# A change to a kernel

A Trainium2 kernel in raw Bass. Each change is traced through the code before it is run; then its result is given, and at the end why.

## The inputs

From the reference program:

~~~python
D_MODEL = 2048
BATCH = 1
SEQ = 256
DEPTH = 1
D_MIX = D_MODEL
D_LRU = D_MIX // 2
D_RET = D_MIX - D_LRU
LRU_BLOCKS = 8
LRU_BLOCK_W = D_LRU // LRU_BLOCKS
CONV_W = 4
LRU_C = 8.0
RET_HEADS = 8
RET_HD = D_RET // RET_HEADS
CHUNK = 128
ROPE_BASE = 10000.0
D_FF = ((8 * D_MODEL + 3 * 256 - 1) // (3 * 256)) * 256
EPS = 1e-6
SPLITS = (D_LRU, 2 * D_LRU, 2 * D_LRU + D_RET, 2 * D_LRU + 2 * D_RET, 2 * D_LRU + 3 * D_RET)
D_IN = 2 * D_LRU + 4 * D_RET
GRID_W = 64
CTX_LEN = 256
D_SGU = D_MODEL // 4
SGU_HEADS = 4
SGU_HD = D_SGU // SGU_HEADS
SGU_CHUNK = 128
D_MLSTM = D_MODEL // 2
MLSTM_HEADS = 4
MLSTM_HD = D_MLSTM // MLSTM_HEADS
MLSTM_CHUNK = 128
QK_CONV = 3
D_POOL = D_MODEL // 4
POOL_WINDOWS = (2, 4, 8, 16)
POOL_GC = D_POOL // len(POOL_WINDOWS)
N_GATES = 2 * 2 * MLSTM_HEADS
OFF_U = 0
OFF_V = OFF_U + D_SGU
OFF_P = OFF_V + D_SGU
OFF_Q = OFF_P + D_POOL
OFF_O = OFF_Q + D_MLSTM
OFF_K = OFF_O + D_MLSTM
OFF_VM = OFF_K + D_MLSTM
OFF_G = OFF_VM + D_MLSTM
def setup_inputs(seed=0):
    out = dict(first_inputs(seed))
    for name, value in second_inputs(seed + 1).items():
        if name != "x":
            out[name + "_2"] = value
    return out
def setup_inputs(seed=0):
    import zlib
    import numpy as np
    out = dict(_drawn_inputs(seed))
    spreads = {}
    factors = {'ln1_w': 2.794,
     'conv_b': 3.105,
     'gate_a_b': 64.0,
     'gate_x_b': 55.733,
     'ret_gn_w': 6.287,
     'ln2_w': 3.99,
     'final_norm_w': 2.784,
     'ctx_2': 4.078,
     'c_ctx_2': 4.571,
     'ada_b_2': 2.953,
     'norm_mix_2': 4.089,
     'norm_ffn_2': 18.908,
     'sgu_norm_2': 8.0,
     'sgu_b_2': 4.675,
     'mlstm_norm_2': 42.419,
     'pool_scale_2': 3.384,
     'qk_conv_2': 3.285}
    for name, (base, spread) in spreads.items():
        noise = np.random.default_rng([zlib.crc32(name.encode()), seed]).standard_normal(out[name].shape)
        drawn = base * np.exp(spread * noise) if base else spread * noise
        out[name] = __import__('jax').numpy.asarray(drawn.astype(out[name].dtype))
    for name, factor in factors.items():
        out[name] = (out[name] * factor).astype(out[name].dtype)
    return out
~~~

## The kernel

This version passes the check below. Parts that the changes do not touch are left out, as marked.

~~~python
from contextlib import ExitStack
from itertools import chain
import numpy as np
import concourse.bass as bass
from concourse import mybir
ALU = mybir.AluOpType
ACT = mybir.ActivationFunctionType
AX = mybir.AxisListType
F32 = mybir.dt.float32
F32R = mybir.dt.float32r
U32 = mybir.dt.uint32
I32 = mybir.dt.int32
P = 128
NB = 2
T = NB * P
D = 2048
KT = D // P
EPS = 1e-6
CW = 512
CK = 4
CPT = KT // CK
SLOTS_W = 4
LEAD = 2
D_LRU = 1024
LB = D_LRU // P
CONV_W = 4
LRU_C = 8.0
HEADS = 8
W_IN_TILES = 6144 // CW
W_IN_HEAD = 2
D_FF = 5632
FT = D_FF // CW
# ... lines 33 to 38 left out
MD = 256
# ... lines 40 to 62 left out
ADA_ROWS = 6 * D // P
ADA_SLOTS = 3
NORMS = 6
OUT_TILES = D // CW
# ... lines 67 to 78 stand in the diff
D_END = D_STEP + len(ADA_STEP) * ADA_LOOPS
ADA_DOTS = D_END + len(ADA_END)
def used_by(plan, m):
    return max(p for p, (k, _) in enumerate(plan) if k == m) + 1
# ... lines 83 to 89 stand in the diff
def ada_slot(c):
    return (c + 1) % ADA_SLOTS
def ada_loads(c):
    return (c + 1) // ADA_SLOTS + (1 if ada_slot(c) else 0)
S_IN = 0
S_OUT = S_IN + W_IN_TILES * CPT
S_FFN = S_OUT + OUT_TILES * CPT
S_STEP = S_FFN + len(FF_FIRST)
S_END = S_STEP + ADA_LOOPS * len(FF_STEP)
# ... lines 99 to 104 left out
Q_IN = 0
Q_OUT = Q_IN + W_IN_TILES
# ... lines 107 to 111 left out
COL, NCOL = {}, 0
# ... lines 113 to 116 left out
    COL[_name] = (NCOL, _w)
# ... lines 118 to 120 left out
def pause(slots):
    for _ in range(slots):
        yield
# ... lines 124 to 135 left out
def build(nc, a, out):
    with ExitStack() as ctx:
        sems = {}
        def sem(name):
            if name not in sems:
                sems[name] = ctx.enter_context(nc.semaphore(name))
            return sems[name]
        class Chain:
            def __init__(self, eng, name):
                self.eng, self.sem, self.n = eng, sem(name), 0
            def mark(self, ins):
                self.n += 1
                ins.then_inc(self.sem, 1)
# ... lines 149 to 161 left out
        def view(name, where, off, shape, dt=F32):
            return nc.alloc_sbuf_tensor_at(name, [P] + shape, dt, offset=arena_at + 4 * (region[where] + off))
        ident = view("ident", "ident", 0, [P])
        cols = view("cols", "cols", 0, [512])
        modt = view("modt", "modt", 0, [6 * KT, 2])
        X = view("X", "X", 0, [NB, D])
        UH = view("UH", "UH", 0, [KT, T], F32R)
        UL = view("UL", "UL", 0, [KT, T], F32R)
# ... lines 170 to 172 left out
        psum = ctx.enter_context(nc.psum_tensor("bank", [P, 8, CW], F32))
        bank = [psum[:, i, :] for i in range(8)]
        ACC = [bank[0:2], bank[2:4]]
        DB = bank[4:8]
        ALLB = DB + bank[0:4]
        small_at = [0]
        def tiny(name, shape, dt=F32):
# ... lines 180 to 184 left out
        def col(name, j=0, n=1, rows=P):
            o, w = COL[name]
            assert j + n <= w
            return cols[0:rows, o + j:o + j + n]
# ... lines 189 to 191 left out
        rinv = tiny("rinv", [NB])
# ... lines 193 to 196 left out
        lam_t = [tiny(f"lam_t{i}", [LB]) for i in range(5)]
        p_col = tiny("p_col", [LB])
        n_col = tiny("n_col", [LB])
# ... lines 200 to 202 left out
        hi_ready, lo_ready, split_used = sem("hi_ready"), sem("lo_ready"), sem("split_used")
        acc_free_act, acc_free_dve = sem("acc_free_act"), sem("acc_free_dve")
        Pin = view("Pin", "P", 0, [NB, 6144])
        XN = view("XN", "TMP", 0, [NB, D])
# ... lines 207 to 219 left out
        ret_o = view("ret_o", "TMP", 4096, [NB, HEADS, P])
        ret_sq = view("ret_sq", "TMP", 0, [NB, HEADS, P])
        FH = view("FH", "P", 0, [CK, T], F32R)
# ... lines 223 to 228 stand in the diff
        ada_out = view("ada_out", "TMP", 2 * D, [D])
        def half(j):
            return lambda b: Pin[:, b // 4, 1024 * j + (b % 4) * T:1024 * j + (b % 4 + 1) * T]
        def wide(j):
            return Pin[:, :, 1024 * j:1024 * (j + 1)]
# ... lines 234 to 242 left out
        ctx_x = view("ctx_x", "P", 6144, [NB, D])
        ctx_sq = view("ctx_sq", "TMP", 0, [D])
# ... lines 245 to 252 left out
        XN2 = view("XN2", "P", 0, [NB, D])
# ... lines 254 to 309 left out
        class Stream:
            def __init__(self, s):
# ... lines 312 to 321 left out
                else:
                    self.pad, self.v1 = l_pad, l_v1
                    self.kT = lat_half(O_K)
                    self.k_raw = lambda n, b: P2[:, n, O_K + b * P:O_K + (b + 1) * P]
                    self.k_tok = lambda n, o, w: P2[:, n, O_VM + o:O_VM + o + w]
                    self.v = lambda n: P2[:, n, O_VM:O_VM + D_ML]
# ... lines 328 to 337 stand in the diff
        def scan_ap(x, d, n):
            r = x[:, d, n * P:(n + 1) * P]
            return r if d == 0 else r[:, ::-1]
        def last_of(x, d, n):
            t = (n + 1) * P - 1 if d == 0 else n * P
            return x[:, d, t:t + 1]
        def hdim(x):
            return x[:, :].unsqueeze(2)
# ... lines 346 to 354 stand in the diff
                load_chunk(s, s)
            with sp.Fori(1, NCH // SLOTS_W) as i:
                for s in range(SLOTS_W):
                    sp.wait_ge(split_used, lin(s + 1 - SLOTS_W, i, SLOTS_W))
                    load_chunk(lin(s, i, SLOTS_W), s)
            for b in range(NB):
                sp.wait_ge(sem("out_ready"), b + 1)
                sp.dma_start(out.rearrange("o (b p) d -> p (o b) d", p=P)[:, b, :], X[:, b, :]).then_inc(sem("out_stored"), 16)
            sp.wait_ge(sem("out_stored"), 16 * NB)
        @block.gpsimd
        def _(pool):
            pool.wait_ge(sem("x_landed"), 16)
# ... lines 367 to 370 left out
            pool.wait_ge(sem("y1_ready"), 2 * LB)
            pool.dma_start(c_row[:, :, :].rearrange("p r k -> p (r k)"), a["c_rows"].partition_broadcast(P)).then_inc(
                sem("c_row_landed"), 16)
            for dst, name in ((pool_t, "pool_t"), (sgu_w, "sgu_w"), (pool_w, "pool_w"), (keys, "keys"), (mask, "mask"),
                              (wg, "wg")):
                pool.dma_start(dst[tuple(slice(None) for _ in dst.shape)], a[name]).then_inc(sem("tables_landed"), 16)
# ... lines 377 to 389 stand in the diff
                    if m < ADA_SLOTS:
                        used = used_by(ADA_STEP, 9 + m - ADA_SLOTS)
                    else:
                        used = D_STEP + used_by(ADA_STEP, m - ADA_SLOTS)
                    pool.wait_ge(sem("ada_dots"), lin(used, i, len(ADA_STEP)))
                    load_ada(lin(C_STEP + m, i, 9), ada_slot(C_STEP + m))
            for m in range(len(ADA_END)):
                if m < ADA_SLOTS:
                    used = D_END - len(ADA_STEP) + used_by(ADA_STEP, 9 + m - ADA_SLOTS)
                else:
                    used = D_END + m - ADA_SLOTS + 1
                pool.wait_ge(sem("ada_dots"), used)
                load_ada(C_END + m, ada_slot(C_END + m))
            pool.wait_ge(sem("ada_dots"), ADA_DOTS)
            pool.dma_start(ctx_x[:, :, :], a["ctx"].rearrange("o (b p) d -> p (o b) d", p=P)).then_inc(
                sem("ctx_landed"), 16)
# ... lines 406 to 423 left out
        def _(pe):
# ... lines 425 to 443 left out
                        pe.wait_ge(sem("u_ready"), KT * call + CK * max(m + 1, 2))
                    products(n + m, ACC[par], m * CK, CK, i, per, UH, UL, first=m == 0, last=m == CPT - 1)
                    next(work, None)
            def linear_among(n0, q0, t0, tiles, work, call=None):
                for t in range(t0, tiles):
                    tile(n0 + CPT * t, q0 + t, (q0 + t) % 2, work=work, call=call if t == t0 else None)
                for _ in work:
                    pass
            def linear(n0, q0, tiles):
                with pe.Fori(0, tiles // 2) as i:
                    for par in range(2):
                        tile(n0 + CPT * par, q0 + par, (q0 + par) % 2, i, 2 * CPT, 2)
                if tiles % 2:
                    tile(n0 + CPT * (tiles - 1), q0 + tiles - 1, (q0 + tiles - 1) % 2)
# ... lines 458 to 464 left out
            def norm_turned(rows, call, xn):
                pe.wait_ge(sem("xn_ready"), NB * (xn_made[rows] + 1))
                turn(lambda j, m: xn[:, m % 2, (2 * j + m // 2) * P:(2 * j + m // 2 + 1) * P], ALLB, "xn_turned")
            def turn_part(r, x, banks):
                for j in range(2):
                    for m in range(4):
                        k = CK * r + 2 * j + m // 2
                        mm = pe.transpose(banks[j][:, m * P:(m + 1) * P], x[:, m % 2, k * P:(k + 1) * P], ident[:, :])
                    mm.then_inc(sem("xn_turned"), 1)
# ... lines 474 to 482 stand in the diff
                turn(lambda j, m: Pin[:, m % 2, (2 * j + m // 2) * P:(2 * j + m // 2 + 1) * P], DB, "lru_x_turned")
                yield from pause(9)
                pe.wait_ge(acc_free_act, Q_IN + 4 + 2)
                pe.wait_ge(acc_free_dve, Q_IN + 4 + 2)
                pe.wait_ge(sem("lru_x_ready"), 4)
                turn(lambda j, m: Pin[:, m % 2, 1024 + (2 * j + m // 2) * P:1024 + (2 * j + m // 2 + 1) * P], DB,
# ... lines 489 to 531 left out
                mm = pe.matmul(DB[2 + h // 4][:, (h % 4) * P:(h % 4 + 1) * P], qT(h)[:, P:T], ret_r[:, h, :],
                               start=True, stop=True)
            mm.then_inc(sem("ret_cross"), 1)
# ... lines 535 to 543 stand in the diff
                    at, k = n + p, m[kind]
                    m[kind] += 1
                    if k == 0 and kind in "gu":
                        q = Q_FFN + 2 * tile + "gu".index(kind)
# ... lines 548 to 553 stand in the diff
                            pe.wait_ge(sem("ffT_ready"), lin(CK * tile, i, CK))
                        products(at, ACC[1], k * CK, CK, i, len(FF_STEP), UH, UL, first=k == 0, last=k == CPT - 1)
                    else:
                        if k == 0:
                            pe.wait_ge(sem("ffT_ready"), lin(CK * (down + 1), i, CK))
                        pe.wait_ge(sem("down_added"), lin(2 + OUT_TILES * down + k - 1, i, OUT_TILES))
                        products(at, DB[2 * (k % 2):2 * (k % 2) + 2], 0, CK, i, len(FF_STEP), FH, FL)
                    next(work, None)
            def turn_ff(i=None, nth=0):
                pe.wait_ge(sem("ff_ready"), lin(nth + 1, i, 1))
                for j in range(2):
                    for m in range(4):
# ... lines 566 to 572 stand in the diff
                turn_ff(i, 1)
            step(FF_STEP, S_END, tile=FT - 1, down=FT - 2)
            turn_ff(nth=FT - 1)
            def ctx_turned():
                pe.wait_ge(sem("xn_ready"), NB * (xn_made[2] + 1))
                pe.wait_ge(sem("ffT_ready"), CK * FT)
                turn_part(0, ctx_x, ACC[1])
                yield
                pe.wait_ge(acc_free_act, Q_FFN + 2 + 2 * FT)
                turn_part(1, ctx_x, ACC[0])
                yield
                pe.wait_ge(sem("u_ready"), KT * 2 + CK)
# ... lines 585 to 657 left out
                        pe.wait_ge(sem("u_ready"), KT * 3 + CK * (r - 1))
# ... lines 659 to 664 left out
                pe.wait_ge(sem("u_ready"), KT * 4)
# ... lines 666 to 813 left out
        def _(act):
            seq = Chain(act, "act_chain")
            def hi(n, i=None, per=0):
                if i is None and n >= NCH:
                    return
                act.wait_ge(raw_landed[n % SLOTS_W], lin(16 * (n // SLOTS_W + 1), i, 16 * per // SLOTS_W))
                act.activation(WH[:, n % SLOTS_W, :], raw[:, n % SLOTS_W, :], ACT.Copy).then_inc(hi_ready, 1)
# ... lines 821 to 826 left out
            def linear(n0, q0, tiles, evacuate):
                pairs = tiles // 2
                last = n0 + tiles * CPT == NCH
                with act.Fori(0, pairs - last) as i:
                    for par in range(2):
                        tile(n0 + CPT * par, lambda: evacuate((q0 + par) % 2, lin(par, i, 2)), i, 2 * CPT)
                for t in range(2 * (pairs - last), tiles):
                    tile(n0 + CPT * t, lambda: evacuate((q0 + t) % 2, t))
            def linear_among(n0, q0, t0, tiles, evacuate, work):
                for t in range(t0, tiles):
                    tile(n0 + CPT * t, lambda: evacuate((q0 + t) % 2, t), work=work)
                for _ in work:
                    pass
            def to(dst, width):
                def evacuate(par, t):
                    act.activation(dst(t), ACC[par][0][:, 0:width], ACT.Copy).then_inc(acc_free_act, 1)
                return evacuate
            def nothing(par, t):
                act.sem_inc(acc_free_act, 1)
            def norm_rows(call):
                x, xn = norm_of[call]
                act.wait_ge(sem("norm_begins"), call + 1)
                act.activation(norm_sq[call][1], x[:, 1, :], ACT.Square, accum_out=ss[:, 1:2]).then_inc(sem("ss_ready"), 1)
                act.wait_ge(sem("ms_ready"), call + 1)
                act.activation(rms[:, :], ms[:, :], ACT.Sqrt).then_inc(sem("rms_ready"), 1)
                act.wait_ge(sem("rinv_ready"), call + 1)
                if xn is not None:
                    act.activation(xn[:, 1, :], x[:, 1, :], ACT.Copy, scale=rinv[:, 1:2]).then_inc(sem("xn_ready"), 1)
            def norm_turned(rows, call, scale, bias=None, normed=False):
                if not normed:
                    norm_rows(rows)
                for j in range(8):
                    act.wait_ge(sem("xn_turned"), 8 * call + j + 1)
                    for m in range(2):
                        k = 2 * j + m
                        src = ALLB[j][:, m * T:(m + 1) * T]
                        if bias is None:
                            ins = act.activation(UH[:, k, :], src, ACT.Copy, scale=scale(k))
# ... lines 865 to 870 stand in the diff
                    if j == 0:
                        act.wait_ge(split_used, used)
                    for m in range(2):
                        k = CK * r + 2 * j + m
                        src = banks[j][:, m * T:(m + 1) * T]
                        seq.mark(act.activation(UH[:, k, :], src, ACT.Identity, scale=scale(k), bias=bias(k)))
                    seq.sync()
                    for m in range(2):
                        k = CK * r + 2 * j + m
# ... lines 880 to 893 stand in the diff
                    act.wait_ge(sem("lru_x_turned"), j + 1)
                    act.activation(lru_x[:, 2 * j:2 * j + 2, CONV_W - 1:],
                                   DB[j][:, :].rearrange("p (b t) -> p b t", t=T), ACT.Copy).then_inc(sem("lru_x_ready"), 1)
# ... lines 897 to 912 left out
                act.wait_ge(sem("lam_ready"), 1)
# ... lines 914 to 939 left out
            act.activation(Pin[:, :, C_G:C_G + 1024], Pin[:, :, C_G:C_G + 1024], ACT.Silu).then_inc(sem("ret_gate"), 1)
            act.wait_ge(sem("gn_var"), 1)
            act.activation(gn[1][:, :], gn[0][:, :], ACT.Sqrt).then_inc(sem("gn_root"), 1)
            for j in range(4):
                act.wait_ge(sem("ret_turned"), j + 1)
                for m in range(2):
                    h = 2 * j + m
                    act.activation(UH[:, LB + h, :], bank[j][:, m * T:(m + 1) * T], ACT.Copy,
                                   scale=col("gnw", h)).then_inc(sem("ret_yh_ready"), 1)
            def conditions():
                yield from pause(6)
# ... lines 951 to 959 stand in the diff
                    hi(n + LEAD + p, i, len(FF_STEP))
                    next(work, None)
                    m[kind] += 1
                    if kind == "g" and m[kind] == CPT:
                        act.wait_ge(split_used, lin(n + p + 1, i, len(FF_STEP)))
# ... lines 965 to 988 stand in the diff
            def ctx_turned():
                yield
# ... lines 991 to 993 left out
            work = ctx_turned()
# ... lines 995 to 1011 left out
            def keys_back(S, banks):
                if S.lat:
                    act.wait_ge(sem("v1_ready"), 1)
                for j in range(4):
                    act.wait_ge(sem("k_back"), 4 * S.s + j + 1)
                    act.activation(S.k_tok(j // 2, (j % 2) * CW, CW), banks[j][:, :], ACT.Copy,
                                   scale=float(MD) ** -0.5).then_inc(sem("k_tok_ready"), 1)
# ... lines 1019 to 1073 left out
            def mixers():
# ... lines 1075 to 1084 left out
                for g in range(len(PW)):
                    act.wait_ge(sem("pool_y_ps"), g // 2 * 2 + 2)
                    act.activation(pool_y[:, g, :], DB[2 + g // 2][:, (g % 2) * T:(g % 2 + 1) * T], ACT.Copy,
                                   scale=col("pscale", g)).then_inc(sem("pool_y_kept"), 1)
# ... lines 1089 to 1116 left out
            for step, d, n in L.steps:
# ... lines 1118 to 1124 left out
                for h in range(MH):
# ... lines 1126 to 1130 left out
                    act.activation(ml_t[:, h % 2, :], ACC[h % 2][1][:, 0:VA], ACT.Copy,
                                   scale=co[:, 2, d, n, h:h + 1]).then_inc(sem("inter_ready"), 1)
# ... lines 1133 to 1154 left out
            act.wait_ge(sem("u_ready"), KT * 5)
# ... lines 1156 to 1210 left out
        def _(dve):
            link = Chain(dve, "dve_chain")
            def lo(n, i=None, per=0):
                if i is None and n >= NCH:
                    return
                dve.wait_ge(hi_ready, lin(n + 1, i, per))
                dve.tensor_tensor(WL[:, n % SLOTS_W, :], raw[:, n % SLOTS_W, :], WH[:, n % SLOTS_W, :].bitcast(F32),
                                  ALU.subtract).then_inc(lo_ready, 1)
# ... lines 1219 to 1224 left out
            def linear(n0, q0, tiles, evacuate):
                pairs = tiles // 2
                last = n0 + tiles * CPT == NCH
                with dve.Fori(0, pairs - last) as i:
                    for par in range(2):
                        tile(n0 + CPT * par, lambda: evacuate((q0 + par) % 2, lin(par, i, 2)), i, 2 * CPT)
                for t in range(2 * (pairs - last), tiles):
                    tile(n0 + CPT * t, lambda: evacuate((q0 + t) % 2, t))
            def linear_among(n0, q0, t0, tiles, evacuate, work):
                for t in range(t0, tiles):
                    tile(n0 + CPT * t, lambda: evacuate((q0 + t) % 2, t), work=work)
                for _ in work:
                    pass
            def to(dst, width):
                def evacuate(par, t):
                    dve.tensor_copy(dst(t), ACC[par][1][:, 0:width]).then_inc(acc_free_dve, 1)
                return evacuate
            def add_to_x(par, t):
                for b in range(NB):
                    x = X[:, b, bass.ds(t * CW, CW)]
                    ins = dve.tensor_tensor(x, ACC[par][b][:, :], x, ALU.add)
                ins.then_inc(acc_free_dve, 1)
            def norm_rows(call):
                x, xn = norm_of[call]
                dve.sem_inc(sem("norm_begins"), 1)
                link(dve.tensor_tensor_reduce(norm_sq[call][0], x[:, 0, :], x[:, 0, :], 1.0, 0.0, ALU.mult, ALU.add, ss[:, 0:1]))
                dve.wait_ge(sem("ss_ready"), call + 1)
                dve.tensor_scalar(ms[:, :], ss[:, :], 1.0 / D, EPS, ALU.mult, ALU.add).then_inc(sem("ms_ready"), 1)
                dve.wait_ge(sem("rms_ready"), call + 1)
                dve.reciprocal(rinv[:, :], rms[:, :]).then_inc(sem("rinv_ready"), 1)
# ... lines 1255 to 1260 stand in the diff
                    for m in range(2):
                        k = CK * r + 2 * j + m
                        dve.tensor_tensor(UL[:, k, :], banks[j][:, m * T:(m + 1) * T], UH[:, k, :].bitcast(F32),
                                          ALU.subtract).then_inc(sem("u_ready"), 1)
            def norm_turned(rows, call, scale, bias=None, normed=False):
                if not normed:
                    norm_rows(rows)
                for k in range(KT):
                    src = ALLB[k // 2][:, (k % 2) * T:(k % 2 + 1) * T]
                    dve.wait_ge(sem("uh_ready"), KT * call + k // 2 * 2 + 2)
                    if bias is None:
                        ins = dve.scalar_tensor_tensor(UL[:, k, :], src, scale(k), UH[:, k, :].bitcast(F32), ALU.mult,
                                                       ALU.subtract)
                    else:
                        link(dve.tensor_scalar(mod_tmp[:, k % 2, :], src, scale(k), bias(k), ALU.mult, ALU.add))
# ... lines 1276 to 1306 stand in the diff
                for j in range(4):
                    dve.wait_ge(sem("lru_x_ready"), j + 1)
                    for tap in range(CONV_W):
                        for b in (2 * j, 2 * j + 1):
                            w, x = col("conv", tap * LB + b), lru_x[:, b, tap:tap + T]
# ... lines 1312 to 1371 left out
            for j in range(4):
                dve.wait_ge(sem("ret_scores"), j + 1)
                for m in range(2):
                    h = 2 * j + m
                    ins = dve.tensor_tensor(ret_s[:, h, :, :], DB[j][:, m * T:(m + 1) * T].rearrange("p (n q) -> p n q", q=P),
# ... lines 1377 to 1409 left out
            def ada_dot(p, plan, chunk0, dots0, i=None):
# ... lines 1411 to 1413 left out
                if dots0 + p:
                    dve.wait_ge(sem("ada_dots"), lin(dots0 + p, i, len(ADA_STEP)))
                dve.tensor_tensor_reduce(ada_out[:, :], ada_w[ada_slot(c)][:, :], c_row[:, r, :], 1.0, 0.0, ALU.mult, ALU.add,
                                         ada_sum[:, p:p + 1]).then_inc(sem("ada_dots"), 1)
            def modulation(dots, made, pairs, pair0, singles, single0, i=None):
                dve.wait_ge(sem("ada_dots"), lin(dots, i, len(ADA_STEP)))
                if pairs:
                    both = modt[:, bass.ds(lin(pair0, i, 3), pairs), :]
                    s = ada_sum[:, 0:2 * pairs].rearrange("p (k r) -> p k r", r=2)
                    dve.tensor_tensor(both, s, both, ALU.add).then_inc(sem("mod_ready"), 1)
                if singles:
# ... lines 1425 to 1447 stand in the diff
                for k in range(CK):
                    dve.wait_ge(sem("ffh_ready"), lin(CK * nth + k // 2 * 2 + 2, i, CK))
                    dve.tensor_tensor(FL[:, k, :], bank[2 + k // 2][:, (k % 2) * T:(k % 2 + 1) * T],
                                      FH[:, k, :].bitcast(F32), ALU.subtract).then_inc(sem("ffT_ready"), 1)
            def add_down(n, j, i=None, per=0):
                dve.wait_ge(split_used, lin(n + 1, i, per))
                for b in range(NB):
                    x = X[:, b, j * CW:(j + 1) * CW]
                    ins = dve.tensor_tensor(x, DB[2 * (j % 2) + b][:, :], x, ALU.add)
                ins.then_inc(sem("down_added"), 1)
            def step(kinds, n, i=None, tile=0, plan=(), chunk0=0, dots0=0, work=iter(())):
                m = dict.fromkeys(kinds, 0)
                for p, kind in enumerate(kinds):
                    lo(n + LEAD + p, i, len(FF_STEP))
                    if p < len(plan):
                        ada_dot(p, plan, chunk0, dots0, i)
                    next(work, None)
                    m[kind] += 1
                    if kind == "u" and m[kind] == CPT:
                        dve.wait_ge(split_used, lin(n + p + 1, i, len(FF_STEP)))
# ... lines 1468 to 1476 stand in the diff
                modulation(D_STEP + len(ADA_STEP), 5, 3, 5, 6, 2, i)
            def ctx_rows():
                yield from pause(8)
                modulation(ADA_DOTS, 4 + 2 * ADA_LOOPS, 0, 0, 8, 2 + 6 * ADA_LOOPS)
                for r in range(2):
                    link(dve.scalar_tensor_tensor(sc_mix[:, r, :], modt[:, KT:2 * KT, r], 1.0, col("nmix", 0, KT), ALU.add,
# ... lines 1483 to 1494 stand in the diff
                for r in range(4):
                    turned_part(r, 2, CTX_BANKS[r])
                    yield
            work = ctx_turned()
            step(FF_LAST, S_LAST, work=work)
            for _ in work:
                pass
            dve.wait_ge(sem("down_added"), 2 + FT * OUT_TILES)
# ... lines 1503 to 1572 left out
            def updates(S, steps, banks=ALLB):
# ... lines 1574 to 1585 left out
                for q, (d, n, h) in enumerate(todo):
# ... lines 1587 to 1589 left out
                    for kt in range(MKT):
                        s = st[:, d, h, kt, :]
                        ins = dve.scalar_tensor_tensor(s, s, co[:, 4, d, n, h:h + 1], banks[MKT * (h % depth) + kt][:, 0:VA],
# ... lines 1593 to 1615 left out
                dve.wait_ge(sem("rinv_ready"), 4)
# ... lines 1617 to 1650 left out
            def mixers():
# ... lines 1652 to 1654 left out
                dve.wait_ge(sem("ctx_landed"), 32)
# ... lines 1656 to 1662 left out
                for b in range(NB):
                    v = P2[:, b, O_V:O_P]
                    ins = dve.scalar_tensor_tensor(v, v, rinv[:, b:b + 1], sgu_n[:, :], ALU.mult, ALU.mult)
# ... lines 1666 to 1668 left out
                for n in range(NB):
                    for h in range(SH):
                        u = P2[:, n, O_U + h * P:O_U + (h + 1) * P]
                        ins = dve.scalar_tensor_tensor(u, DB[n][:, h * P:(h + 1) * P], col("sgub", h), u, ALU.add, ALU.mult)
# ... lines 1673 to 1703 left out
            for step, d, n in L.steps:
# ... lines 1705 to 1708 left out
                for h in range(MH):
# ... lines 1710 to 1720 left out
                    else:
                        ins = dve.scalar_tensor_tensor(y, t[:, 0:MD], den[:, 1:2], y, ALU.mult, ALU.add)
# ... lines 1723 to 1756 left out
            def add_gated(par, t):
                for b in range(NB):
                    ins = dve.tensor_tensor(g_tmp[:, b, :], ACC[par][b][:, :], gb1[:, bass.ds(t * CW, CW)], ALU.mult)
# ... lines 1760 to 1902 left out
def tables():
# ... lines 1904 to 1916 left out
    for g, w in enumerate(PW):
        def box(n):
            i = np.arange(n)
            lo, hi = np.clip(i - w // 2, 0, n), np.clip(i - w // 2 + w, 0, n)
# ... lines 1921 to 1933 left out
def layout(v):
# ... lines 1935 to 1966 left out
    cols = np.zeros((P, NCOL), np.float32)
# ... lines 1968 to 1995 left out
~~~

## The check

Each version is built for the chip and then run in the instruction-level simulator with its race detector on. The run must end, and the outputs must be finite and agree with the reference within bounds. A version can fail by a data race, a semaphore race, a deadlock, NaN or inf, wrong values, a read of memory that it has not written, or a refusal by the build. The simulator fills memory that was never written with NaN and refuses most reads of bytes that still belong to an earlier tile. The race detector takes semaphore waits and drains, with what follows from them, as order. Queue order serves between TensorE's matmuls and transposes, except in the row-tile case below; on another engine it does not order a compute instruction's write after an earlier compute instruction's read, whatever the distance. It also counts as data races, when nothing orders them, two engines on one PSUM bank and 32-partition quadrant, reads included; two matmuls from different row tiles of one tiling mode into one bank and quadrant; and two Pool instructions in which different Q7 cores both read or both write the same 16 partitions, the cores being counted from each operand's start partition. A wait on an engine's compute instruction covers its earlier compute instructions. Most reads of SBUF or PSUM bytes last written under another tensor's name are refused, padding included.

## Change 1, to the kernel above

~~~diff
--- before.py
+++ after.py
@@ -67,12 +67,12 @@
 FF_FIRST = "gggguuuu"
 FF_STEP = "gggguuuudddd"
 FF_LAST = "dddd"
-ADA_OUT = ((0, 0), (0, 1), (1, 0), (1, 1))
-ADA_FIRST = ((0, 0), (0, 1), (1, 0), (1, 1), (2, 0), (2, 1), (3, 0), (4, 0))
+ADA_OUT = ((0, 0), (0, 1), (1, 0), (1, 1), (2, 0), (2, 1))
+ADA_FIRST = ((0, 0), (0, 1), (1, 0), (1, 1), (2, 0), (3, 0))
 ADA_STEP = ((0, 0), (0, 1), (1, 0), (1, 1), (2, 0), (2, 1)) + tuple((m, 0) for m in range(3, 9))
 ADA_END = tuple((m, 0) for m in range(8))
 ADA_LOOPS = FT - 2
-C_FIRST, C_STEP = 2, 7
+C_FIRST, C_STEP = 3, 7
 C_END = C_STEP + 9 * ADA_LOOPS
 D_FIRST = len(ADA_OUT)
 D_STEP = D_FIRST + len(ADA_FIRST)
@@ -83,7 +83,7 @@
 def ada_order():
     def single(k, n):
         return [2 * KT + k + j for j in range(n)]
-    order = [0, 1] + [2, 3, 4] + single(0, 2)
+    order = [0, 1, 2] + [3, 4] + single(0, 2)
     for i in range(ADA_LOOPS):
         order += [5 + 3 * i + k for k in range(3)] + single(2 + 6 * i, 6)
     return order + single(2 + 6 * ADA_LOOPS, 8)
@@ -223,6 +223,7 @@
         FL = view("FL", "P", 1024, [CK, T], F32R)
         ff_g = view("ff_g", "P", 2048, [NB, CW])
         ff = view("ff", "P", 3072, [NB, CW])
+        ff_sq = view("ff_sq", "P", 2048, [D])
         fnw = view("fnw", "P", 4096, [D])
         c_row = view("c_row", "P", 6144, [2, D])
         ada_w = [view("ada_w0", "P", 10240, [D]), view("ada_w1", "TMP", 0, [D]), view("ada_w2", "TMP", D, [D])]
@@ -328,10 +329,11 @@
                     self.A, self.lf, self.b, self.M, self.wk, self.ex = l_rows
                 self.steps = [(step, d, step if d == 0 else NB - 1 - step) for step in range(NB) for d in range(2)]
         streams = [Stream(0), Stream(1)]
-        norm_of = ((X, XN), (X, XN), (ctx_x, ctx_x), (X, None), (X, X), (X, XN2))
-        norm_sq = [(XN[:, 0, :], XN[:, 1, :])] * 2 + [(ada_out[:, :], ctx_sq[:, :])] + [(XN[:, 0, :], XN[:, 1, :])] * 2 + \
+        norm_of = ((X, None), (X, None), (ctx_x, ctx_x), (X, None), (X, X), (X, XN2))
+        norm_sq = [(XN[:, 0, :], XN[:, 1, :]), (ada_out[:, :], ff_sq[:, :])] + [(ada_out[:, :], ctx_sq[:, :])] + [(XN[:, 0, :], XN[:, 1, :])] * 2 + \
                   [(XN2[:, 0, :], XN2[:, 1, :])]
-        xn_made = [0, 1, 2, 3, 3, 4]
+        xn_made = [0, 0, 0, 1, 1, 2]
+        O_LAST = S_OUT + (OUT_TILES - 1) * CPT
         C_LAST = S_CTX + (CTX_TILES - 1) * CPT
         def span(n):
             return slice(n * P, (n + 1) * P)
@@ -346,9 +348,9 @@
         block = ctx.enter_context(nc.Block())
         @block.sync
         def _(sp):
+            sp.dma_start(ident[:, :], a["ident"]).then_inc(sem("ident_landed"), 16)
+            sp.dma_start(cols[:, 0:NCOL], a["cols"]).then_inc(sem("cols_landed"), 16)
             sp.dma_start(X[:, :, :], a["x"].rearrange("o (b p) d -> p (o b) d", p=P)).then_inc(sem("x_landed"), 16)
-            sp.dma_start(cols[:, 0:NCOL], a["cols"]).then_inc(sem("cols_landed"), 16)
-            sp.dma_start(ident[:, :], a["ident"]).then_inc(sem("ident_landed"), 16)
             def load_chunk(c, s):
                 sp.dma_start(raw[:, s, :], a["wstream"][c]).then_inc(raw_landed[s], 16)
             for s in range(SLOTS_W):
@@ -377,13 +379,14 @@
             pool.dma_start(fnw[:, :], a["fnw"].partition_broadcast(P)).then_inc(sem("tables_landed"), 16)
             def load_ada(c, s):
                 pool.dma_start(ada_w[s][:, :], a["ada"][c]).then_inc(ada_landed[s], 16)
-            for c in range(C_FIRST + 1):
+            for c in range(ADA_SLOTS):
                 load_ada(c, ada_slot(c))
-            pool.wait_ge(sem("xn_turned"), 16)
-            for c in range(C_FIRST + 1, C_FIRST + 3):
-                load_ada(c, ada_slot(c))
-            for c in range(C_FIRST + 3, C_STEP):
-                pool.wait_ge(sem("ada_dots"), D_FIRST + used_by(ADA_FIRST, c - C_FIRST - ADA_SLOTS))
+            for c in range(ADA_SLOTS, C_STEP):
+                before = c - ADA_SLOTS
+                if before < C_FIRST:
+                    pool.wait_ge(sem("ada_dots"), used_by(ADA_OUT, before))
+                else:
+                    pool.wait_ge(sem("ada_dots"), D_FIRST + used_by(ADA_FIRST, before - C_FIRST))
                 load_ada(c, ada_slot(c))
             with pool.Fori(0, ADA_LOOPS) as i:
                 for m in range(9):
@@ -474,9 +477,10 @@
             def u_ready(call):
                 pe.wait_ge(sem("u_ready"), KT * (call + 1))
             pe.wait_ge(sem("ident_landed"), 16)
-            norm_turned(0, 0, XN)
-            u_ready(0)
-            linear(S_IN, Q_IN, W_IN_HEAD)
+            pe.wait_ge(sem("x_landed"), 16)
+            for r in range(4):
+                turn_part(r, X, bank[2 * r:2 * r + 2])
+            linear_among(S_IN, Q_IN, 0, W_IN_HEAD, iter(()), call=0)
             def lru():
                 pe.wait_ge(acc_free_act, Q_IN + W_IN_HEAD + 2)
                 pe.wait_ge(acc_free_dve, Q_IN + W_IN_HEAD + 2)
@@ -535,9 +539,20 @@
             pe.wait_ge(sem("ret_o_ready"), 1)
             turn(lambda j, m: ret_o[:, m % 2, 2 * j + m // 2, :], bank[0:4], "ret_turned")
             pe.wait_ge(sem("y1_ready"), 2 * LB)
-            linear(S_OUT, Q_OUT, OUT_TILES)
-            norm_turned(1, 1, XN)
-            u_ready(1)
+            def rows_turned(r):
+                pe.wait_ge(acc_free_dve, Q_OUT + r + 3)
+                if r >= 2:
+                    pe.wait_ge(sem("u_ready"), KT + CK * (r - 1))
+                turn_part(r, X, DB[2 * (r % 2):2 * (r % 2) + 2])
+            def rows_among():
+                yield from pause((OUT_TILES - 1) * CPT)
+                for r in range(3):
+                    rows_turned(r)
+                    yield
+            linear_among(S_OUT, Q_OUT, 0, OUT_TILES, rows_among())
+            def rows_last():
+                rows_turned(3)
+                yield
             def step(kinds, n, i=None, tile=0, down=0, work=iter(())):
                 m = dict.fromkeys(kinds, 0)
                 for p, kind in enumerate(kinds):
@@ -548,6 +563,8 @@
                         pe.wait_ge(acc_free_act, lin(q + 1, i, 2))
                         pe.wait_ge(acc_free_dve, lin(q + 1, i, 2))
                     if kind == "g":
+                        if i is None and tile == 0:
+                            pe.wait_ge(sem("u_ready"), KT + CK * (k + 1))
                         products(at, ACC[0], k * CK, CK, i, len(FF_STEP), UH, UL, first=k == 0, last=k == CPT - 1)
                     elif kind == "u":
                         if k == 0 and tile:
@@ -566,7 +583,7 @@
                         k = 2 * j + m // 2
                         mm = pe.transpose(bank[2 + j][:, m * P:(m + 1) * P], ff[:, m % 2, k * P:(k + 1) * P], ident[:, :])
                 mm.then_inc(sem("ff_turned"), 1)
-            step(FF_FIRST, S_FFN)
+            step(FF_FIRST, S_FFN, work=rows_last())
             turn_ff()
             with pe.Fori(0, ADA_LOOPS) as i:
                 step(FF_STEP, S_STEP, i, tile=1)
@@ -865,6 +882,15 @@
                         else:
                             ins = act.activation(UH[:, k, :], src, ACT.Identity, scale=scale(k), bias=bias(k))
                         ins.then_inc(sem("uh_ready"), 1)
+            def scaled_part(r, call, banks, scale, used=0):
+                for j in range(2):
+                    act.wait_ge(sem("xn_turned"), 8 * call + 2 * r + j + 1)
+                    if used:
+                        act.wait_ge(split_used, used)
+                    for m in range(2):
+                        k = CK * r + 2 * j + m
+                        act.activation(UH[:, k, :], banks[j][:, m * T:(m + 1) * T], ACT.Copy, scale=scale(k)).then_inc(
+                            sem("uh_ready"), 1)
             def turned_part(r, call, banks, scale, bias, used):
                 for j in range(2):
                     act.wait_ge(sem("xn_turned"), 8 * call + 2 * r + j + 1)
@@ -880,14 +906,21 @@
                         src = banks[j][:, m * T:(m + 1) * T]
                         act.activation(src, src, ACT.Identity, scale=scale(k), bias=bias(k)).then_inc(sem("uh_ready"), 1)
             act.wait_ge(sem("cols_landed"), 16)
-            act.wait_ge(sem("lam_abs"), 1)
-            act.activation(lam_t[1][:, :], lam_t[0][:, :], ACT.Exp, scale=-1.0).then_inc(sem("lam_exp"), 1)
-            for m in range(LEAD):
-                hi(m)
+            for r in range(4):
+                scaled_part(r, 0, bank[2 * r:2 * r + 2], lambda k: col("ln1", k))
+                if r < LEAD:
+                    hi(r)
             act.sem_inc(acc_free_act, 2)
-            norm_turned(0, 0, lambda k: col("ln1", k))
-            to_pin = to(lambda t: Pin[:, 0, bass.ds(t * CW, CW)], CW)
-            linear(S_IN, Q_IN, W_IN_HEAD, to_pin)
+            def to_pin(par, t):
+                act.activation(Pin[:, 0, t * CW:(t + 1) * CW], ACC[par][0][:, :], ACT.Copy, scale=rinv[:, 0:1]).then_inc(
+                    acc_free_act, 1)
+            def start():
+                norm_rows(0)
+                yield
+                act.wait_ge(sem("lam_abs"), 1)
+                act.activation(lam_t[1][:, :], lam_t[0][:, :], ACT.Exp, scale=-1.0).then_inc(sem("lam_exp"), 1)
+                yield
+            linear_among(S_IN, Q_IN, 0, W_IN_HEAD, to_pin, start())
             def lru():
                 yield
                 for j in range(4):
@@ -951,9 +984,19 @@
                 act.wait_ge(sem("c_row_landed"), 16)
                 for r in range(2):
                     act.activation(c_row[:, r, :], c_row[:, r, :], ACT.Silu).then_inc(sem("c_row_ready"), 1)
-                    yield from pause(3)
+                    yield from pause(2)
+                yield from pause(3)
+                for r in range(3):
+                    rows_part(r)
+                    yield
+            def rows_part(r):
+                scaled_part(r, 1, DB[2 * (r % 2):2 * (r % 2) + 2], lambda k: col("ln2", k), O_LAST + r + 1)
             linear_among(S_OUT, Q_OUT, 0, OUT_TILES, nothing, conditions())
-            norm_turned(1, 1, lambda k: col("ln2", k))
+            def rows_last():
+                yield
+                rows_part(3)
+                norm_rows(1)
+                yield
             def step(kinds, n, i=None, tile=0, work=iter(())):
                 m = dict.fromkeys(kinds, 0)
                 for p, kind in enumerate(kinds):
@@ -965,24 +1008,21 @@
                         if tile:
                             act.wait_ge(sem("ff_ready"), lin(tile, i, 1))
                         for b in range(NB):
-                            ins = act.activation(ff_g[:, b, :], ACC[0][b][:, :], ACT.Silu)
+                            ins = act.activation(ff_g[:, b, :], ACC[0][b][:, :], ACT.Silu, scale=rinv[:, b:b + 1])
                         ins.then_inc(acc_free_act, 2)
             def turned(i=None, nth=0):
                 act.wait_ge(sem("ff_turned"), lin(nth + 1, i, 1))
                 for k in range(CK):
                     act.activation(FH[:, k, :], bank[2 + k // 2][:, (k % 2) * T:(k % 2 + 1) * T], ACT.Copy).then_inc(
                         sem("ffh_ready"), 1)
-            step(FF_FIRST, S_FFN)
+            step(FF_FIRST, S_FFN, work=rows_last())
             turned()
             with act.Fori(0, ADA_LOOPS) as i:
                 step(FF_STEP, S_STEP, i, tile=1)
                 turned(i, 1)
-            def ctx_rows():
-                yield from pause(10)
-                norm_rows(2)
-                yield
-            step(FF_STEP, S_END, tile=FT - 1, work=ctx_rows())
+            step(FF_STEP, S_END, tile=FT - 1)
             turned(nth=FT - 1)
+            norm_rows(2)
             CTX_BANKS = (ACC[1], ACC[0], ACC[1], DB[0:2])
             def ctx_part(r):
                 turned_part(r, 2, CTX_BANKS[r], lambda k: sc_mix[:, 1, k:k + 1], lambda k: modt[:, k, 1:2], S_END + 2 * CPT)
@@ -1255,6 +1295,13 @@
                 dve.wait_ge(sem("rinv_ready"), call + 1)
                 if xn is not None:
                     dve.tensor_scalar(xn[:, 0, :], x[:, 0, :], rinv[:, 0:1], None, ALU.mult).then_inc(sem("xn_ready"), 1)
+            def scaled_part(r, call, banks, scale):
+                for j in range(2):
+                    dve.wait_ge(sem("uh_ready"), KT * call + CK * r + 2 * j + 2)
+                    for m in range(2):
+                        k = CK * r + 2 * j + m
+                        dve.scalar_tensor_tensor(UL[:, k, :], banks[j][:, m * T:(m + 1) * T], scale(k),
+                                                 UH[:, k, :].bitcast(F32), ALU.mult, ALU.subtract).then_inc(sem("u_ready"), 1)
             def turned_part(r, call, banks):
                 for j in range(2):
                     dve.wait_ge(sem("uh_ready"), KT * call + CK * r + 2 * j + 2)
@@ -1276,31 +1323,38 @@
                         ins = dve.tensor_tensor(UL[:, k, :], mod_tmp[:, k % 2, :], UH[:, k, :].bitcast(F32), ALU.subtract)
                     ins.then_inc(sem("u_ready"), 1)
             dve.wait_ge(sem("cols_landed"), 16)
-            o = COL["ada_b"][0]
-            link(dve.tensor_copy(modt[:, :, :], cols[:, o:o + 6 * KT].unsqueeze(2).to_broadcast([P, 6 * KT, 2])))
-            z, s, s2, acc, e = lam_t[1], lam_t[2], lam_t[3], lam_t[4], lam_t[0]
-            dve.scalar_tensor_tensor(lam_t[0][:, :], col("lam", 0, LB), -1.0, col("lam", 0, LB), ALU.mult, ALU.max).then_inc(sem("lam_abs"), 1)
-            dve.wait_ge(sem("lam_exp"), 1)
-            link(dve.tensor_scalar(s[:, :], z[:, :], 2.0, None, ALU.add))
-            link(dve.reciprocal(s[:, :], s[:, :]))
-            link(dve.tensor_tensor(s[:, :], s[:, :], z[:, :], ALU.mult))
-            link(dve.tensor_tensor(s2[:, :], s[:, :], s[:, :], ALU.mult))
-            link(dve.memset(acc[:, :], 1.0 / 19))
-            for n in range(17, 0, -2):
-                link(dve.tensor_tensor(acc[:, :], acc[:, :], s2[:, :], ALU.mult))
-                link(dve.tensor_scalar(acc[:, :], acc[:, :], 1.0 / n, None, ALU.add))
-            link(dve.tensor_tensor(acc[:, :], acc[:, :], s[:, :], ALU.mult))
-            link(dve.tensor_scalar(e[:, :], col("lam", 0, LB), -1.0, 0.0, ALU.mult, ALU.max))
-            link(dve.scalar_tensor_tensor(acc[:, :], acc[:, :], 2.0, e[:, :], ALU.mult, ALU.add))
-            link.mark(dve.tensor_scalar(p_col[:, :], acc[:, :], LRU_C, None, ALU.mult))
-            dve.tensor_scalar(n_col[:, :], acc[:, :], -LRU_C, None, ALU.mult).then_inc(sem("lam_ready"), 1)
-            for m in range(LEAD):
-                lo(m)
+            for r in range(4):
+                scaled_part(r, 0, bank[2 * r:2 * r + 2], lambda k: col("ln1", k))
+                if r < LEAD:
+                    lo(r)
             dve.sem_inc(acc_free_dve, 2)
-            dve.wait_ge(sem("x_landed"), 16)
-            norm_turned(0, 0, lambda k: col("ln1", k))
-            to_pin = to(lambda t: Pin[:, 1, bass.ds(t * CW, CW)], CW)
-            linear(S_IN, Q_IN, W_IN_HEAD, to_pin)
+            def to_pin(par, t):
+                dve.tensor_scalar(Pin[:, 1, t * CW:(t + 1) * CW], ACC[par][1][:, :], rinv[:, 1:2], None, ALU.mult).then_inc(
+                    acc_free_dve, 1)
+            def start():
+                norm_rows(0)
+                dve.wait_ge(sem("rinv_ready"), 1)
+                yield
+                o = COL["ada_b"][0]
+                link(dve.tensor_copy(modt[:, :, :], cols[:, o:o + 6 * KT].unsqueeze(2).to_broadcast([P, 6 * KT, 2])))
+                z, s, s2, acc, e = lam_t[1], lam_t[2], lam_t[3], lam_t[4], lam_t[0]
+                dve.scalar_tensor_tensor(lam_t[0][:, :], col("lam", 0, LB), -1.0, col("lam", 0, LB), ALU.mult, ALU.max).then_inc(sem("lam_abs"), 1)
+                dve.wait_ge(sem("lam_exp"), 1)
+                link(dve.tensor_scalar(s[:, :], z[:, :], 2.0, None, ALU.add))
+                link(dve.reciprocal(s[:, :], s[:, :]))
+                link(dve.tensor_tensor(s[:, :], s[:, :], z[:, :], ALU.mult))
+                link(dve.tensor_tensor(s2[:, :], s[:, :], s[:, :], ALU.mult))
+                link(dve.memset(acc[:, :], 1.0 / 19))
+                for n in range(17, 0, -2):
+                    link(dve.tensor_tensor(acc[:, :], acc[:, :], s2[:, :], ALU.mult))
+                    link(dve.tensor_scalar(acc[:, :], acc[:, :], 1.0 / n, None, ALU.add))
+                link(dve.tensor_tensor(acc[:, :], acc[:, :], s[:, :], ALU.mult))
+                link(dve.tensor_scalar(e[:, :], col("lam", 0, LB), -1.0, 0.0, ALU.mult, ALU.max))
+                link(dve.scalar_tensor_tensor(acc[:, :], acc[:, :], 2.0, e[:, :], ALU.mult, ALU.add))
+                link.mark(dve.tensor_scalar(p_col[:, :], acc[:, :], LRU_C, None, ALU.mult))
+                dve.tensor_scalar(n_col[:, :], acc[:, :], -LRU_C, None, ALU.mult).then_inc(sem("lam_ready"), 1)
+                yield
+            linear_among(S_IN, Q_IN, 0, W_IN_HEAD, to_pin, start())
             def lru():
                 link(dve.memset(lru_x[:, :, 0:CONV_W - 1], 0.0))
                 yield from pause(2)
@@ -1425,23 +1479,36 @@
                     one = modt[:, bass.ds(lin(2 * KT + single0, i, 6), singles), 0]
                     dve.tensor_tensor(one, ada_sum[:, 2 * pairs:2 * pairs + singles], one, ALU.add).then_inc(sem("mod_ready"), 1)
                 dve.wait_ge(sem("mod_ready"), lin(made, i, 2))
+            def rows_part(r):
+                scaled_part(r, 1, DB[2 * (r % 2):2 * (r % 2) + 2], lambda k: col("ln2", k))
             def out_dots():
-                yield from pause(10)
+                yield from pause(9)
                 dve.wait_ge(sem("c_row_ready"), 2)
                 for p in range(len(ADA_OUT)):
                     ada_dot(p, ADA_OUT, 0, 0)
+                    if p >= 4:
+                        rows_part(p - 4)
                     yield
-                modulation(D_FIRST, 1, 2, 0, 0, 0)
+                modulation(D_FIRST, 1, 3, 0, 0, 0)
+                rows_part(2)
+                yield
+            def rows_last():
+                yield
+                rows_part(3)
+                dve.wait_ge(sem("ada_dots"), D_FIRST + 2)
+                norm_rows(1)
+                dve.wait_ge(sem("rinv_ready"), 2)
+                yield
             linear_among(S_OUT, Q_OUT, 0, OUT_TILES, add_to_x, out_dots())
             dve.wait_ge(acc_free_dve, Q_FFN + 2)
-            norm_turned(1, 1, lambda k: col("ln2", k))
             dve.sem_inc(sem("down_added"), 2)
             def up(i=None, nth=0):
                 dve.wait_ge(acc_free_act, lin(Q_FFN + 2 + 2 * (nth + 1), i, 2))
                 if nth:
                     dve.wait_ge(sem("ff_turned"), lin(nth, i, 1))
                 for b in range(NB):
-                    ins = dve.tensor_tensor(ff[:, b, :], ACC[1][b][:, :], ff_g[:, b, :], ALU.mult)
+                    ins = dve.scalar_tensor_tensor(ff[:, b, :], ACC[1][b][:, :], rinv[:, b:b + 1], ff_g[:, b, :], ALU.mult,
+                                                   ALU.mult)
                 ins.then_inc(sem("ff_ready"), 1)
                 dve.sem_inc(acc_free_dve, 2)
             def turned(i=None, nth=0):
@@ -1468,9 +1535,9 @@
                         up(i, tile)
                     if kind == "d":
                         add_down(n + p, m[kind] - 1, i, len(FF_STEP))
-            step(FF_FIRST, S_FFN, plan=ADA_FIRST, chunk0=C_FIRST, dots0=D_FIRST)
+            step(FF_FIRST, S_FFN, plan=ADA_FIRST, chunk0=C_FIRST, dots0=D_FIRST, work=rows_last())
             turned()
-            modulation(D_STEP, 3, 3, 2, 2, 0)
+            modulation(D_STEP, 3, 2, 3, 2, 0)
             with dve.Fori(0, ADA_LOOPS) as i:
                 step(FF_STEP, S_STEP, i, tile=1, plan=ADA_STEP, chunk0=C_STEP, dots0=D_STEP)
                 turned(i, 1)
@@ -1483,12 +1550,11 @@
                                                   ALU.mult))
                 link(dve.scalar_tensor_tensor(sc_ffn[:, :], modt[:, 4 * KT:5 * KT, 0], 1.0, col("nffn", 0, KT), ALU.add,
                                               ALU.mult))
-                yield from pause(2)
-                dve.wait_ge(sem("ctx_landed"), 16)
-                norm_rows(2)
                 yield
             step(FF_STEP, S_END, tile=FT - 1, plan=ADA_END, chunk0=C_END, dots0=D_END, work=ctx_rows())
             turned(nth=FT - 1)
+            dve.wait_ge(sem("ctx_landed"), 16)
+            norm_rows(2)
             CTX_BANKS = (ACC[1], ACC[0], ACC[1], DB[0:2])
             def ctx_turned():
                 yield
~~~

### Trace

1. Hunks in order.
- ADA tables: `ADA_OUT` 4→6 dots, `ADA_FIRST` 8→6, `C_FIRST` 2→3; `ada_order` regrouped.
- `ff_sq` added at P 2048..4096, over `ff_g` and `ff`.
- `norm_of[0]`, `norm_of[1]` lose XN; `norm_sq[1]` becomes `ada_out`/`ff_sq`; `xn_made` renumbered; `O_LAST` added.
- SP: ident and cols load before X.
- Pool: the `xn_turned` 16 wait goes; ada loads wait on `ada_dots`.
- PE: raw X is transposed in parts, call 0 into banks 0-7, call 1 into DB inside the last output tile and the first FFN step; `u_ready` waits per chunk.
- ACT and DVE: `scaled_part`, `rows_part`, `start`, `rows_last`; rinv applied at evacuation; `norm_rows(2)` moved after the END step.

2. ADA counts. `D_FIRST`=6 and `D_STEP`=6+6=12, as before (4+8). Chunks: OUT 0,1,2; FIRST 3,4 (pairs) and 5,6 (singles); `C_STEP`=7. Order list: `[0,1,2]`, `[3,4]`, two singles, which matches `modulation(D_FIRST, 1, 3, ...)` and `modulation(D_STEP, 3, 2, 3, 2, 0)`.

3. Pool slots. `ada_slot(c)=(c+1)%3`: chunks 0,1,2 go to slots 1,2,0. Chunk 3 waits 2 dots, chunk 4 waits 4, chunk 5 waits 6, chunk 6 waits 6+2=8 (chunk 3's dots). In the loop at i=0, chunk 7 waits `used_by(ADA_STEP, 6)`=10; chunk 4's last dot is number 6+4=10. Chunk 8 waits 11 (chunk 5) and chunk 9 waits 12 (chunk 6). All are exact. The dropped `xn_turned` wait protected XN (TMP 0..4096, slots 1 and 2); call 1 no longer writes XN, and call 0's squares precede `y1_ready`.

4. Start. DVE loses `wait_ge(sem("x_landed"), 16)`. Does it read X unordered? PE waits `x_landed`, ACT waits `xn_turned`, DVE waits `uh_ready`; X is read by DVE only after all four parts. ACT reads X after its own `xn_turned` waits. Order follows transitively.

5. Banks at start. Tile 0 writes banks 0,1 after `KT * call + CK * max(m + 1, 2)`=8 for m=0, so parts 0 and 1 (banks 0-3) have been read by DVE, and by ACT before each `uh_ready`. Parts 2 and 3 lie in banks 4-7, outside ACC. At m=3 the wait is 16. The DB transposes in `lru` come after that.

6. Could `start` deadlock? ACT does `hi(0)`, `hi(1)` between parts, DVE the matching `lo`. The body of `tile` is left out; in the printed `step`, `hi`/`lo` precede `next(work)`. ACT waits `norm_begins` 1 and DVE issues it; DVE waits `ss_ready`, ACT gives it; then ms, rms, rinv. Second slot: DVE gives `lam_abs`, ACT `lam_exp`. No cycle. `lam_t[0]` is rewritten as `e` only after `lam_exp`.

7. Scaling. ACT evacuates token block 0 with `rinv[:, 0:1]`, DVE block 1 with `rinv[:, 1:2]`. A [P,1] scale on a Copy is within what the Trainium skill gives for ACTIVATE. Calls for tiles 2 to 11 are left out; a `to_pin` taking an integer t suits `linear_among`. A row scale commutes with the product, so values agree.

8. Output tiles. PE: `pause(12)`, then `rows_turned(0)` after chunk 12, (1) after 13, (2) after 14. `acc_free_dve` Q_OUT+3 is the initial 2 plus tile 0; r=2 needs Q_OUT+5, tile 2, which DVE has added before it enters chunk 12's slot. X columns 512r..512r+511 are tile r. ✓.
ACT: 6 pauses, Silu at chunks 6 and 8, pauses through chunk 12, `rows_part(0..2)` at 13, 14, 15.
DVE: 9 pauses, dots 0-3 at chunks 9-12, dot 4 with part 0 at 13, dot 5 with part 1 at 14, modulation and part 2 at 15. `c_row_ready` 2 comes at ACT chunk 8, before DVE chunk 9.

9. UH overwritten too early? ACT part r waits `O_LAST + r + 1`: chunk 12+r has finished with UH and UL rows 4r..4r+3. DVE writes UL after `uh_ready`. That wait closes it.

10. Cycle among those three? PE after chunk 14 waits `u_ready` 20, given by DVE at slot 13, which needs `lo(15)` and hence `hi(15)`, done by ACT in slot 13 before part 0. ACT part 0 needs `xn_turned` 10 and chunk 12, both already past. ACT part 2 needs chunk 14 and `rows_turned(2)`; ACT's `hi(16)`, `hi(17)` need slots freed by chunks 12 and 13. It progresses. DB[0:2] is refilled only after `u_ready` 20, DB[2:4] by r=3 only after 24.

11. First FFN step. g chunk k waits `KT + CK*(k+1)`: 20, 24, 28, 32. PE issues part 3 after g0, needing tile 3 added (Q_OUT+6) and 24. ACT and DVE take part 3 in slot 1; ACT waits `O_LAST+4`. g3 waits for 32, independent of the later slots. No cycle.

12. `norm_rows(1)`. DVE waits `ada_dots` 6+2=8, both FIRST dots so far, then writes `ada_out` through `link`; dot 2 follows. ACT's Square writes `ff_sq`. Do `ff_g` and `ff` race with it? ACT passes `ms_ready`, which follows DVE's `ss_ready` wait, before writing `ff_g`; DVE passed `ss_ready` before `ff`. Nothing reads `ff_sq`. All X adds finished by `wait_ge(acc_free_dve, Q_FFN + 2)`.

13. `down_added` is raised by 2 before part 3 has been read from DB. The first down product also waits `ffT_ready`, which DVE gives later in program order, after part 3's `u_ready`. Closed by that wait.

14. rinv reuse. ACT reads it in g evacuation, DVE in `up` (one PSUM input, one SBUF, legal). `norm_rows(2)` rewrites it: DVE waits `rms_ready`, covering ACT; its own last `up` read is covered through `ff_ready`, `ff_turned`, `ffh_ready` in `turned`. Call 1's rewrite likewise follows `acc_free_dve` and `rms_ready`.

15. `norm_rows(2)` and numbering. `ctx_landed` 16 is waited; PE waits `xn_ready` 2*(0+1)=2, and only call 2 has marked so far. Calls 4 and 5 give 1 and 2. PE reaches `ctx_turned` after `turn_ff(nth=FT-1)`, which both engines answer before the norm. `ctx_sq` overlies `ada_w1`, whose dots end before `norm_begins`.

16. Weighing: no fault found. The riskiest access is the in-place refill of UH during the last output tile; `O_LAST + r + 1` on `split_used` closes it. What remains open is the left-out `tile` bodies and the later `to_pin` calls. The forecast is that the version passes.

Verdict before the run: it passes the check (chance of passing: 84 in 100).

### Result

The version passed the check. It also gave the right result on a Trainium2 chip.

## Why change 1 passed

A near version failed with a data race:

~~~text
RaceCondition: Single-core race (core 0)
WRITE(ada_out_106) without proper synchronization with prior op WRITE(ada_out_106) which is DVE instruction #258, but this WRITE is only synchronized with DVE instructions through #256.
Prior Instruction I-11001 : DVE TENSOR_TENSOR_REDUCE wait:S[ada_dots]>=7 out=[dt.float32@ada_out_106_set:[[2048, 128], [1, 2048]], dt.float32@ada_sum_65_set+1:[[12, 128], [1, 1]]] in=[dt.float32@ada_w1_104_set:[[2048, 128], [1, 2048]], dt.float32@c_row_102_set+2048:[[4096, 128], [1, 2048]], 0, 1] isa_opcode=174 verify=True op_name=TENSOR_TENSOR_REDUCE rd1_en=True subdim=0 shape=CustomDveShape.TTSS imm2=0.0 row=1 perf_max=0 stateful=False 
[cut]
~~~

From that version to this one:

~~~diff
--- before.py
+++ after.py
@@ -1496,4 +1496,5 @@
                 yield
                 rows_part(3)
+                dve.wait_ge(sem("ada_dots"), D_FIRST + 2)
                 norm_rows(1)
                 dve.wait_ge(sem("rinv_ready"), 2)
~~~

The easiest place to break is the scratch `ada_out`. The new `norm_sq[1]` sends the DVE square of `norm_rows(1)` there, and `ada_dot` writes the same bytes. `step(FF_FIRST, S_FFN, plan=ADA_FIRST, ..., work=rows_last())` runs the dot before `next(work, None)` in each slot, so slot 1 issues dot p=1 and then `norm_rows(1)`.

With `D_FIRST` = 6, that dot waits `ada_dots` >= 7 and raises it to 8. `dve.wait_ge(sem("ada_dots"), D_FIRST + 2)` therefore waits for exactly that write.

The near version lacks only this line. Its message names a prior `TENSOR_TENSOR_REDUCE` with `wait:S[ada_dots]>=7`, reading `ada_w1` (slot 1, chunk 3) and `c_row` at +2048 (r=1): this is dot p=1, DVE instruction #258. The second write is ordered only through #256. It is not named, but the printed lines leave only the square in `norm_rows(1)`: the next dot, p=2, itself waits `ada_dots` >= 8, and the added wait stands right before that call.

The deciding rule comes from the message: two DVE writes to the same bytes need a wait or an explicit drain between them even on one queue. The Trainium skill's VectorE page agrees in kind, saying the DRAIN does not make a same-engine read-after-write safe. No printed line reads `ada_out`, so wrong numbers on a chip from the near version are doubtful (not run).

The trace in hindsight. Step 12 decided it: it counted 6+2=8 and set that wait before the write of `ada_out`, the very line the near version lacks. It did not say that the line was the only protection against dot p=1, and step 16 ranked the UH refill as riskier.

Recounted: the chunk waits 2, 4, 6, 8 and 10, 11, 12; `u_ready` 20, 24, 28, 32; `xn_ready` 2.

Steps 6, 8 and 10 rested on the left-out `tile` bodies for their slot order, step 7 on left-out calls of `to_pin`, and step 12 on the left-out body of `link`. The pass settles these doubts for the simulator; the chip run gave the right result too.

To carry over. When a norm's discarded square output is moved onto scratch that another DVE instruction also writes, check for a wait that counts the last earlier write, even on the same queue and even if nothing reads the bytes.
